# A change to a kernel

A Trainium2 kernel in Tile. Each change is traced through the code before it is run; then its result is given, and at the end why.

## The inputs

From the reference program:

~~~python
D_MODEL = 1024
BATCH = 1
SEQ = 1024
DEPTH = 2
MEM_LEN = 256
N_MIXERS = 3
HEAD_DIM = 64
N_MIX_HEADS = 12
MIX_WIDTH = N_MIX_HEADS * HEAD_DIM
N_MEM_HEADS = 4
MEM_WIDTH = N_MEM_HEADS * HEAD_DIM
OUT_WIDTH = MIX_WIDTH + MEM_WIDTH
Q_BLOCK = 128
MLA_Q_RANK = 256
MLA_KV_RANK = 128
MLA_NOPE_DIM = 64
MLA_ROPE_DIM = 32
MLA_QK_DIM = MLA_NOPE_DIM + MLA_ROPE_DIM
MLA_V_DIM = 64
ROPE_THETA = 10000.0
MOBA_BLOCK = 256
MOBA_TOPK = 3
D_FF = 2816
CONV_WIDTH = 3
EPS = 1e-6
POS_OFFSET_MAX = 1024
FOX_IN = 3 * MIX_WIDTH + N_MIX_HEADS + MEM_WIDTH
MLA_IN = MLA_Q_RANK + MLA_KV_RANK + MLA_ROPE_DIM + MEM_WIDTH
MOBA_IN = 3 * MIX_WIDTH + MEM_WIDTH
kernel_name = 'hybrid_fox_mla_moba_memxattn_convffn'
~~~

The reference program's inputs, by name, type and shape:

~~~text
x: float32 [1, 1024, 1024]
mem: float32 [1, 256, 1024]
positions: int32 [1, 1024]
norm_mix: float32 [2, 1024]
norm_ffn: float32 [2, 1024]
w_out: float32 [2, 1024, 1024]
mem_norm: float32 [1024]
w_mem_kv: float32 [1024, 512]
mem_q_gain: float32 [2, 64]
mem_k_gain: float32 [2, 64]
fox_w_in: float32 [1, 1024, 2572]
fox_b_f: float32 [1, 12]
fox_q_gain: float32 [1, 64]
fox_k_gain: float32 [1, 64]
mla_w_in: float32 [1, 1024, 672]
mla_qa_norm: float32 [1, 256]
mla_kva_norm: float32 [1, 128]
mla_w_q_up: float32 [1, 256, 1152]
mla_w_kv_up: float32 [1, 128, 1536]
mla_q_gain: float32 [1, 96]
mla_k_gain: float32 [1, 96]
moba_w_in: float32 [0, 1024, 2560]
moba_q_gain: float32 [0, 64]
moba_k_gain: float32 [0, 64]
ffn_w_up: float32 [2, 1024, 5632]
ffn_conv_w: float32 [2, 3, 5632]
ffn_conv_b: float32 [2, 5632]
ffn_w_down: float32 [2, 2816, 1024]
~~~

## The kernel

This version passes the check below. Parts that the changes do not touch are left out, as marked.

~~~python
from contextlib import ExitStack
import concourse.bass as bass
import concourse.tile as tile
from concourse import mybir
from concourse._compat import with_exitstack
F32 = mybir.dt.float32
F32R = mybir.dt.float32r
BF16 = mybir.dt.bfloat16
I32 = mybir.dt.int32
AF = mybir.ActivationFunctionType
OP = mybir.AluOpType
AX = mybir.AxisListType.X
PSUM = bass.MemoryType.PSUM
DRAM = bass.MemoryType.DRAM
P = 128
D = 1024
S = 1024
NT = S // P
ND = D // P
MEM = 256
NH = 12
NMH = 4
HD = 64
# ... lines 24 to 26 left out
QK = 96
# ... lines 28 to 44 left out
FULL_GROUPS = [
# ... lines 46 to 62 left out
def hybrid_kernel(ctx: ExitStack, tc: tile.TileContext, A, out):
# ... lines 64 to 67 left out
    def copy(eng, o, i):
        if eng == "a":
            nc.scalar.copy(o, i)
        elif eng == "v":
            nc.vector.tensor_copy(o, i)
        else:
            nc.gpsimd.tensor_copy(o, i)
    def sub(eng, o, a, b):
        (nc.vector if eng == "v" else nc.gpsimd).tensor_tensor(o, a, b, op=OP.subtract)
    def mul(eng, o, a, b):
        (nc.vector if eng == "v" else nc.gpsimd).tensor_tensor(o, a, b, op=OP.mult)
    def split(hi, lo, src, he="a", le="p"):
        copy(he, hi, src)
        sub(le, lo, src, hi.bitcast(F32))
    def mm(o, l, r, start, stop=False):
        nc.tensor.matmul(o, l, r, start=start, stop=stop, skip_group_check=True)
    def mm3(o, terms):
        n = len(terms)
        for i, (l, r) in enumerate(terms):
            nc.tensor.matmul(o, l, r, start=(i == 0), stop=(i == n - 1))
# ... lines 88 to 92 left out
    def psX():
        return psum.tile([P, 512], F32, name="psX", tag="X", bufs=3)
    ps_turn = [0]
    def psB():
        ps_turn[0] = (ps_turn[0] + 1) % 4
        return psX() if ps_turn[0] else psO()
    def open_pool(name, bufs, **kw):
        return tc.alloc_tile_pool(name=name, bufs=bufs, reuse_waits="tile", **kw)
    const = open_pool("const", 1)
    small = open_pool("small", 2)
    dram = tc.alloc_tile_pool(name="dram", bufs=1, space=DRAM)
    x1_d = dram.tile([S, D], F32, name="x1")
    def late(ins):
        return tc.keep_in_program_order(ins)
    def row_bcast(t, src, n):
        late(nc.sync.dma_start(t, bass.AP(tensor=src.tensor, offset=src.offset, ap=[[0, P], [1, n]])))
    ident = const.tile([P, P], F32, name="ident")
    nc.gpsimd.memset(ident, 1.0)
    nc.gpsimd.affine_select(ident, ident, pattern=[[1, P]], compare_op=OP.is_equal, fill=0.0,
                            base=0, channel_multiplier=-1)
# ... lines 113 to 116 left out
    ones1 = const.tile([P, 64], F32, name="ones1")
# ... lines 118 to 149 left out
    def gains():
        rows = small.tile([16, P], F32, name="g_rows", bufs=1)
        nc.vector.memset(rows, 0.0)
        for i, (key, src, n, scale) in enumerate(GAINS):
            late(nc.sync.dma_start(rows[i:i + 1, 0:n], bass.AP(tensor=src.tensor, offset=src.offset, ap=[[0, 1], [1, n]])))
        px = psX()
        nc.tensor.transpose(px[:, 0:16], rows, ident[:16, :16])
        nc.vector.tensor_copy(g_cols, px[:, 0:16])
        for i, (key, src, n, scale) in enumerate(GAINS):
            if scale is not None:
                nc.vector.tensor_scalar(g_cols[:, i:i + 1], g_cols[:, i:i + 1], scale, None, op0=OP.mult)
    def gc(key, n):
        i = GC[key]
        return g_cols[0:n, i:i + 1]
    def rsqrt(ss, n, width):
        v = small.tile([P, 32], F32, name="rs_v")[:, :width]
        y = small.tile([P, 32], F32, name="rs_y", bufs=6)[:, :width]
        t = small.tile([P, 32], F32, name="rs_t")[:, :width]
        nc.vector.tensor_scalar(v, ss, 1.0 / n, EPS, op0=OP.mult, op1=OP.add)
        nc.vector.tensor_scalar(y.bitcast(I32), v.bitcast(I32), -0.5, 1597463007.0, op0=OP.mult, op1=OP.add)
        for i in range(3):
            nc.vector.tensor_tensor(t, y, y, op=OP.mult)
            nc.vector.scalar_tensor_tensor(t, t, -0.5, v, op0=OP.mult, op1=OP.mult)
            nc.vector.scalar_tensor_tensor(y, t, 1.5, y, op0=OP.add, op1=OP.mult)
        return y
    def sumsq(acc, src, n):
        junk = small.tile([P, 1024], BF16, name="junk", bufs=1)
        nc.scalar.activation(junk[:, :n], src, AF.Square, accum_out=acc)
    class Norm:
        def __init__(self, src, gain):
            self.src, self.gain, self.r, self.h = src, gain, {}, {}
        def stats(self, *ts):
            ss = small.tile([P, 4], F32, name="n_ss", bufs=3)
            for i, t in enumerate(ts):
                sumsq(ss[:, i:i + 1], self.src(t), D)
            y = rsqrt(ss[:, :len(ts)], D, len(ts))
            for i, t in enumerate(ts):
                self.r[t] = y[:, i:i + 1]
        def scale(self, t, h):
            nc.vector.scalar_tensor_tensor(h, self.src(t), self.r[t], self.gain, op0=OP.mult, op1=OP.mult)
            self.h[t] = h
        def apply(self, t, hi, lo):
            ps = psS().rearrange("p (c i) -> p c i", c=ND)
            for c in range(ND):
                nc.tensor.transpose(ps[:, c, :], self.h[t][:, c * P:(c + 1) * P], ident)
            copy("a", hi, ps)
            sub("v", lo, ps, hi.bitcast(F32))
    AHEAD = {0: (2, 3), 2: (4, 5), 4: (6, 7)}
    class Pools:
        pass
    pl = Pools()
    pl.turn = 0
    def slot(name="slot", dt=F32):
# ... lines 203 to 208 stand in the diff
    SPAN = {"max2s": (0.0, 0.4), "prep2s": (0.05, 0.5), "early": (0.55, 1.0), "max2m": (0.0, 0.75), "max2": (0.0, 0.75), "prep2": (0.25, 1.0), "prep1": (0.0, 0.25), "max1": (0.25, 0.8)}
    def attention(heads, ahead, offset=0, bg=None):
        def maxpass(h):
            mA = small.tile([P, 12], F32, name="mA")
            def chunk(segs, n, col):
                px = psX()
                width = segs[0][2]
                for qt, k0, nk, off, mc, mw in segs:
                    mm(px[:, off:off + nk], h.max_q(qt), h.max_k(k0, nk), True, True)
                    if mw:
                        mm(px[:, off + mc:off + mc + mw], idb, mQ[:, :mw], False, True)
                nc.vector.tensor_reduce(mA[:, col:col + n],
                                        px[:, :n * width].rearrange("p (a b) -> p a b", a=n), axis=AX, op=OP.max)
            def final():
                if len(h.max_chunks) > 4:
                    nc.vector.tensor_tensor(mA[:, 4:8], mA[:, 4:8], mA[:, 8:12], op=OP.max)
                px = psX()
                nc.tensor.transpose(px[:8, :P], mA[:, 0:8], ident)
                row = small.tile([8, P], F32R, name="mrow")
                nc.vector.tensor_scalar(row, px[:8, :P], -1.0, None, op0=OP.mult)
                nc.sync.dma_start(h.QA[h.mrow:h.mrow + 1, :].bitcast(F32), row.bitcast(F32))
            return [lambda c=c: chunk(*c) for c in h.max_chunks] + [final]
        def score_units(h, g):
            half, parts = h.groups[g]
# ... lines 233 to 246 left out
        def probs(ps, w):
            pf = pl.pf.tile([P, 1024], F32, name="pf")[:, :w]
# ... lines 249 to 259 left out
        def av_units(h, g, ph, plo):
            half, parts = h.groups[g]
            def hi(i):
# ... lines 263 to 265 left out
                c0 = q0 - half * 512
                vh, vl = h.v(kt)
# ... lines 268 to 270 left out
            def lo(i):
                kt, q0, n, off = parts[i]
                c0 = q0 - half * 512
                vh, vl = h.v(kt)
# ... lines 275 to 279 left out
        def evacuate(h, half):
            if half == 0:
                h.oh = slot("oh")
                if h.row % 2 == 0:
                    pl.OT[h.row // 2] = h.oh
                    pl.sum[h.row // 2] = small.tile([16, P], F32, name="sums")
# ... lines 286 to 294 left out
        def norm1(r):
# ... lines 296 to 303 left out
        def norm2(r, half):
            raw = pl.OT[r]
            hs = slice(half * 512, half * 512 + 512)
            px = psX()
# ... lines 308 to 313 left out
        with tc.high_priority(offset=offset):
# ... lines 315 to 322 left out
        pl.mark = []
        for i, h in enumerate(heads):
            pl.mark.append(tc.cur_priority)
            side = []
            def add(pieces, a, b):
                side.extend((a + (b - a) * j / len(pieces), f) for j, f in enumerate(pieces))
            if ahead == 2:
# ... lines 330 to 332 left out
                if i + 2 < n:
                    add(heads[i + 2].prep(), *SPAN["prep2s" if short else "prep2"])
                    rest = maxpass(heads[i + 2])
                    if short:
                        add(rest[:EARLY], *SPAN["early"])
                        rest = rest[EARLY:]
# ... lines 339 to 341 left out
            if bg and i in bg:
                side.extend(bg[i])
            side.sort(key=lambda a: a[0])
            total = sum(2 * len(parts) + 1 for half, parts in h.groups)
            done = 0
            def step(unit):
# ... lines 348 to 350 left out
                while side and side[0][0] * total < done:
                    side.pop(0)[1]()
                tick()
            for g in range(len(h.groups)):
                units = score_units(h, g)
                if len(pend) > 1:
                    hi, lo = av_units(*pend.pop(0))
                    units = (los.pop(0) if los else []) + units + hi
                    los.append(lo)
                for u in units:
                    step(u)
            for f in side:
                f[1]()
        for a in pend:
            hi, lo = av_units(*a)
            for u in los.pop(0) + hi:
                u()
            los.append(lo)
        for lo in los:
            for u in lo:
                u()
        while len(later) > 3:
# ... lines 373 to 387 stand in the diff
        for i in range(4):
            nc.tensor.transpose(px[:n, i * P:(i + 1) * P], src(half * 4 + i), ident)
        hs = slice(half * 512, half * 512 + 512)
        nc.scalar.activation(Th[0:n, hs], px[:n, :], AF.Identity, scale=gcol)
        nc.vector.scalar_tensor_tensor(Tl[tl0:tl1, hs], px[:n, :], gcol, Th[0:n, hs].bitcast(F32),
                                       op0=OP.mult, op1=OP.subtract)
    def dup(dst, src):
        nc.sync.dma_start(dst.bitcast(F32), src.bitcast(F32))
    class FoxHead(Head):
        mrow = 66
        def __init__(self, h, qk, v, cum):
            self.row, self.p, self.pv, self.cum = h, qk, v, cum
        def prep(self):
            self.qk_tiles()
            o = (self.row % 2) * HD
            q, k = self.p
            QA, KA, QB, KB = self.QA, self.KA, self.QB, self.KB
            def qt(half):
                load_T(lambda t: q[:, t * P + o:t * P + o + HD], QA, QB, 0, 64, gc("fox_q", HD), HD, half)
                if half:
                    dup(QB[64:128, :], QA[0:64, :])
            def kt(half):
                if not half:
                    dup(KA[64:66, :], self.cum[self.row:self.row + 1])
                load_T(lambda t: k[:, t * P + o:t * P + o + HD], KA, KB, 64, 128, gc("fox_k", HD), HD, half)
                if half:
                    dup(KB[0:64, :], KA[0:64, :])
            def vs():
                self.vh, self.vl = pl.vtile()
                v = self.pv.rearrange("p (t j) -> p t j", t=NT)[:, :, o:o + HD]
# ... lines 418 to 426 left out
        def passes(self, kt, q0, n):
            ks, qs = slice(kt * P, kt * P + P), slice(q0, q0 + n)
            return [(self.KB[:, ks], self.QB[:, qs]), (self.KA[0:67, ks], self.QA[0:67, qs])]
    class MemHead(FoxHead):
        causal = False
        groups = FULL_GROUPS
        max_chunks = FULL_MAX
        def __init__(self, h, L, mq):
            self.h, self.row, self.L, self.mq = h, NH + h, L, mq
        def prep(self):
            self.qk_tiles()
            h = self.h
            q = self.mq[h // 2]
            o = (h % 2) * HD
            QA, KA, QB, KB = self.QA, self.KA, self.QB, self.KB
            def qt(half):
                load_T(lambda t: q[:, t, o:o + HD], QA, QB, 0, 64, gc(f"mem_q{self.L}", HD), HD, half)
                if half:
                    dup(QB[64:128, :], QA[0:64, :])
            def kt():
                g = gc(f"mem_k{self.L}", HD)
                px = psX()
                for t in range(2):
                    nc.tensor.transpose(px[:64, t * P:(t + 1) * P], kmem[:, t, h * HD:(h + 1) * HD], ident)
                nc.scalar.activation(KA[0:64, :MEM], px[:64, :256], AF.Identity, scale=g)
                nc.vector.scalar_tensor_tensor(KB[64:128, :MEM], px[:64, :256], g, KA[0:64, :MEM].bitcast(F32),
                                               op0=OP.mult, op1=OP.subtract)
                nc.vector.tensor_copy(KA[64:66, :MEM], zero1[64:66, 0:1].to_broadcast([2, MEM]))
                dup(KB[0:64, :MEM], KA[0:64, :MEM])
            return [lambda: qt(0), kt, lambda: qt(1)]
# ... lines 457 to 477 stand in the diff
        def max_k(self, k0, nk):
            return self.KA[0:96, k0:k0 + nk]
        def passes(self, kt, q0, n):
            ks, qs = slice(kt * P, kt * P + P), slice(q0, q0 + n)
            return [(self.KB[0:96, ks], self.QA[0:96, qs]), (self.KA[0:96, ks], self.QB[0:96, qs]),
                    (self.KA[0:97, ks], self.QA[0:97, qs])]
    def qk_tiles(pool, order):
# ... lines 485 to 493 stand in the diff
            with tc.high_priority(offset=0 if half else tc.cur_priority - pl.mark[-EARLY_W]):
# ... lines 495 to 501 stand in the diff
                rest.pop(0)()
            def terms(rs, t):
                ts = slice(t * P, (t + 1) * P)
                return [u for r in rs for u in ((pl.OTs[r][0][:, ts], W[r][:, 0]), (pl.OTs[r][0][:, ts], W[r][:, 1]),
                                                (pl.OTs[r][1][:, ts], W[r][:, 0]))]
            def add(t, pb):
                nc.vector.tensor_tensor(x_sb[:, t, hs], x_sb[:, t, hs], pb, op=OP.add)
                if half == 1:
                    after(t)
            order = pl.order
            t0 = 0
            if half == 0:
                pbs = [psS() for t in range(2)]
                pbs = [p[:, i * 512:i * 512 + 512] for p in pbs for i in range(2)]
                for t in range(4):
                    for i, (l, r) in enumerate(terms(order[:-1], t)):
                        mm(pbs[t], l, r, i == 0)
                    if t == 0:
                        load_x()
                    if t == 1:
                        for f in rest:
                            f()
                for t in range(4):
                    for i, (l, r) in enumerate(terms(order[-1:], t)):
                        mm(pbs[t], l, r, False, i == 2)
                    add(t, pbs[t])
                t0 = 4
            for t in range(t0, NT):
# ... lines 530 to 537 stand in the diff
            self.gain = hx.tile([P, D], F32, name="f_gain", bufs=1)
            row_bcast(self.gain, A["norm_ffn"][L], D)
            self.norm = Norm(lambda t: x_sb[:, t, :], self.gain)
        def ready(self, t):
            self.norm.stats(t)
        def run(self, finish):
            L = self.L
            wu, wd = A["ffn_w_up"][L], A["ffn_w_down"][L]
            rp, wp, hp, fc = open_pool("f_raw", 2), open_pool("f_w", 3), open_pool("f_h", 1), open_pool("f_const", 1)
            cp, gp, dr, dp = open_pool("f_c", 3), open_pool("f_g", 3), open_pool("f_dr", 1), open_pool("f_d", 2)
            cw = fc.tile([P, 4, 2 * NCH], F32, name="cw")
            Th = [hp.tile([P, ND, 512], F32R, name=f"fTh{i}") for i in range(2)]
            Tl = [hp.tile([P, ND, 512], F32R, name=f"fTl{i}") for i in range(2)]
            raws, W, WD, G = {}, {}, {}, {}
            def load_up(c):
                for j in range(2):
                    raw = rp.tile([P, ND, P], F32, name="wu_raw")
                    col = j * DFF + c * P
                    nc.sync.dma_start(raw, wu[:, col:col + P].rearrange("(c p) j -> p c j", p=P))
                    raws[c, j] = raw
            def split_up(c, j):
                w = wp.tile([P, 2, ND, P], F32R, name="wu_w")
                split(w[:, 0], w[:, 1], raws.pop((c, j)), "a", "p")
                W[c, j] = w
            def load_down(c):
                raw = dr.tile([P, D], F32, name="wd_raw")
                nc.sync.dma_start(raw, wd[c * P:(c + 1) * P, :])
                raws[c, 2] = raw
# ... lines 566 to 569 left out
            def taps(c):
# ... lines 571 to 574 left out
                px = psX()
# ... lines 576 to 581 left out
            for t in range(NT):
                self.norm.scale(t, cp.tile([P, D], F32, name="cv"))
# ... lines 584 to 621 left out
            def down(c0, tiles, last):
                cs = (c0, c0 + 1)
                for t in tiles:
                    ts = slice(t * P, (t + 1) * P)
                    for half in range(2):
                        hs = slice(half * 512, half * 512 + 512)
                        pb = psB()
# ... lines 629 to 655 left out
    pl.slots = slots = open_pool("slots", 18)
    pl.OT, pl.sum, pl.rows = {}, {}, {}
    hp, wr, wp = open_pool("h0", 1), open_pool("w0r", 3), open_pool("w0", 10)
    Th, Tl = zip(*((hp.tile([P, ND, P], F32R, name=f"hTh{t}"), hp.tile([P, ND, P], F32R, name=f"hTl{t}"))
                   for t in range(NT)))
    fwin = A["fox_w_in"][0]
    def load_w(c, after=lambda d: None):
        W = []
        n = 256 if c == 6 else 396 if c == 0 else 384
        for d in range(ND):
            after(d)
            rows = fwin[d * P:(d + 1) * P, :]
            if c == 0:
                if d % 2 == 0:
                    two = slot("w0_raw").rearrange("p (c j) -> p c j", c=2)
                    rows = fwin[d * P:(d + 2) * P, :].rearrange("(c p) j -> p c j", p=P)
# ... lines 672 to 687 left out
    def project(W, t):
        n = W[0][0].shape[1]
        pb = psB()
        mm3(pb[:, :n], [u for d in range(ND) for u in ((Th[t][:, d], W[d][0]), (Th[t][:, d], W[d][1]),
                                                       (Tl[t][:, d], W[d][0]))])
        return pb
    xt = [slot("xt") for t in range(NT)]
# ... lines 695 to 703 left out
    def pair(c, W, extra=()):
        extra = list(extra)
        q, k, v = slot("q"), slot("k"), slot("v")
        ss = small.tile([P, NT, 4], F32, name="ss")
# ... lines 708 to 729 left out
        for i, T in ((0, q), (2, k)):
# ... lines 731 to 733 left out
    class Memory:
# ... lines 735 to 742 left out
        def stats(self):
            self.norm.stats(0, 1)
            for t in range(2):
                self.norm.scale(t, self.xm[t])
        def apply(self, t):
            if t == 0:
                self.mT = [[slot("mT", F32R).rearrange("p (c i) -> p c i", c=ND) for t in range(2)] for i in range(2)]
            self.norm.apply(t, self.mT[0][t], self.mT[1][t])
# ... lines 751 to 763 left out
        def finish(self):
            pb = [self.ps[:, t * 512:(t + 1) * 512] for t in range(2)]
            ss = small.tile([P, 2, NMH], F32, name="m_ss", bufs=1)
# ... lines 767 to 777 left out
        def pieces(self):
            return ([lambda t=t: self.apply(t) for t in range(2)] + [lambda c=c: self.products(c) for c in range(ND)] +
                    [self.finish])
    def gates():
# ... lines 782 to 785 left out
        nc.scalar.activation(lf, lf, AF.Tanh, scale=0.5)
# ... lines 787 to 794 left out
        hl = slot("pre_hl", F32R)[:, 0:4 * NT * NH].rearrange("p (u i t h) -> p u i t h", u=2, i=2, t=NT)
# ... lines 796 to 800 left out
        pc = psS()
# ... lines 802 to 806 left out
    def mem_q_norm(ssm, tiles):
        r = rsqrt(ssm.rearrange("p t h -> p (t h)"), HD, 32).rearrange("p (t h) -> p t h", t=NT)
        for i in range(2):
            mqv = tiles[i].rearrange("p t (h d) -> p t h d", h=2)
            mul("p", mqv, mqv, r[:, :, 2 * i:2 * i + 2, None].to_broadcast([P, NT, 2, HD]))
    norm0.scale(0, slot("ht"))
    W = load_w(0, lambda d: norm0.apply(0, Th[0], Tl[0]) if d == 4 else None)
    memory = Memory()
# ... lines 815 to 820 left out
    W = load_w(1)
    pair(1, W, memory.pieces())
    W = load_w(2)
    pair(2, W, [gates, gains])
    W = load_w(3)
    for c in range(3, 6):
        pair(c, W)
        W = load_w(c + 1)
    ssm = small.tile([P, NT, NMH], F32, name="ssm")
    for t in range(NT):
        if t == 2:
            p_last = tc.cur_priority
        pb = project(W, t)
# ... lines 834 to 837 left out
    mem_q_norm(ssm, mq0)
    for p in (wp, wr, hp):
        p.release()
    qkp, vp = open_pool("qk0", 1), open_pool("v0", 3)
    pl.pf, pl.p, pl.nplo = open_pool("pf0", 2), open_pool("p0", 3), 3
    def vtile():
        vh = vp.tile([P, NT, 65], F32R, name="vh")
        vl = vp.tile([P, NT, 64], F32R, name="vl")
        nc.vector.tensor_copy(vh[:, :, 64], ones1[:, 0:NT])
        return vh, vl
    pl.vtile = vtile
    pl.OTs = {}
    def split_out(r):
        hi, lo = slot("oth", F32R), slot("otl", F32R)
        split(hi, lo, pl.OT[r], "a", "v" if r % 2 else "p")
        pl.OTs[r] = (hi, lo)
    pl.split_out = split_out
    qk_tiles(qkp, (1, 2, 0))
    pl.const_rows = 2
    fox = [FoxHead(h, QKV[h // 2][0], QKV[h // 2][1], cum) for h in range(NH)]
    mem = [MemHead(h, 0, mq0) for h in range(NMH)]
    rest = attention(fox + mem, 2, offset=tc.cur_priority - p_last)
    for p in (pl.p, pl.pf, vp, qkp):
        p.release()
    xp = open_pool("x0", 1, side="right")
    hx = open_pool("hx0", 1, side="right")
    x_sb = xp.tile([P, NT, D], F32, name="x_sb")
    ffn = FFN(0, hx)
    def load_x0():
# ... lines 867 to 906 stand in the diff
            nc.vector.tensor_scalar(k, ang, 0.15915494309189535, turn, op0=OP.mult, op1=OP.add)
            nc.vector.tensor_scalar(k, k, MAGIC, None, op0=OP.add)
            nc.vector.tensor_scalar(k, k, MAGIC, None, op0=OP.subtract)
            nc.vector.scalar_tensor_tensor(r, k, -TWO_PI_1, ang, op0=OP.mult, op1=OP.add)
            nc.vector.scalar_tensor_tensor(r, k, -TWO_PI_2, r, op0=OP.mult, op1=OP.add)
            nc.vector.scalar_tensor_tensor(r, k, -TWO_PI_3, r, op0=OP.mult, op1=OP.add)
            if add:
                nc.vector.tensor_scalar(r, r, add, None, op0=OP.add)
            nc.vector.tensor_scalar(r, r, 3.1415925, -3.1415925, op0=OP.min, op1=OP.max)
            nc.scalar.activation(dst, r, AF.Sin)
    def rope(x, n, t0, nt):
# ... lines 918 to 1072 stand in the diff
_INS = ['x', 'mem', 'positions', 'norm_mix', 'norm_ffn', 'w_out', 'mem_norm', 'w_mem_kv', 'mem_q_gain', 'mem_k_gain',
        'fox_w_in', 'fox_b_f', 'fox_q_gain', 'fox_k_gain', 'mla_w_in', 'mla_qa_norm', 'mla_kva_norm', 'mla_w_q_up',
        'mla_w_kv_up', 'mla_q_gain', 'mla_k_gain', 'ffn_w_up', 'ffn_conv_w', 'ffn_conv_b', 'ffn_w_down']
_OUT = ((1, 1024, 1024), 'float32')
def kernel(**inputs):
    import numpy as _np
    import concourse.bacc as _bacc
    import concourse.tile as _tile
    from concourse import mybir as _mybir
    from concourse.bass_utils import run_bass_kernel_spmd as _run
    nc = _bacc.Bacc("TRN2", target_bir_lowering=False, num_devices=1)
    arrays, args = {}, {}
    for name in _INS:
        a = _np.ascontiguousarray(inputs[name])
        arrays[f"in_{name}_dram"] = a
# ... lines 1088 to 1093 left out
~~~

## The check

Each version is built for the chip and then run in the instruction-level simulator with its race detector on. The run must end, and the outputs must be finite and agree with the reference within bounds. A version can fail by a data race, a semaphore race, a deadlock, NaN or inf, wrong values, a read of memory that it has not written, or a refusal by the build. The simulator fills memory that was never written with NaN and refuses most reads of bytes that still belong to an earlier tile. Tile gives a tile its slot at its first write; tiles of one tag take their slots in the order in which the code first writes them, while other ready work may be reordered; a deadlock over slots is found when the kernel is built. The race detector takes semaphore waits and drains, with what follows from them, as order. Queue order serves between TensorE's matmuls and transposes, except in the row-tile case below; on another engine it does not order a compute instruction's write after an earlier compute instruction's read, whatever the distance. It also counts as data races, when nothing orders them, two engines on one PSUM bank and 32-partition quadrant, reads included; two matmuls from different row tiles of one tiling mode into one bank and quadrant; and two Pool instructions in which different Q7 cores both read or both write the same 16 partitions, the cores being counted from each operand's start partition. A wait on an engine's compute instruction covers its earlier compute instructions. Most reads of SBUF or PSUM bytes last written under another tensor's name are refused, padding included.

## Change 1, to the kernel above

~~~diff
--- before.py
+++ after.py
@@ -203,6 +203,7 @@
         return pl.slots.tile([P, 1024], dt, name=name, tag="slot")
     LATER = (8, 20, 22)
     EARLY = 6
+    GEND = 0.1
     HELD = 8
     EARLY_W = 1
     EV = "v"
@@ -373,15 +374,16 @@
             tick()
         return [a[1] for a in sorted(later, key=lambda a: a[0])]
     class Head:
+        L = 0
         o = {}
         causal = True
         groups = CAUSAL_GROUPS
         max_chunks = CAUSAL_MAX
         def qk_tiles(self):
             self.QA, self.KA, self.QB, self.KB = pl.qk[pl.nqk % len(pl.qk)]
-            if pl.nqk < len(pl.qk):
+            if pl.nqk < len(pl.qk) or (self.L and not self.causal):
                 for T, a, b in ((self.QA, 64, 67), (self.KA, 64, 67), (self.KA, 96, 97))[:pl.const_rows]:
-                    copy("v", T[a:b, :], ones1[a:b, 0:1].to_broadcast([b - a, S]))
+                    copy("p" if self.L else "v", T[a:b, :], ones1[a:b, 0:1].to_broadcast([b - a, S]))
             pl.nqk += 1
     def load_T(src, Th, Tl, tl0, tl1, gcol, n, half):
         px = psX()
@@ -457,21 +459,22 @@
         def v(self, kt):
             return VHm[:, kt, self.h], VLm[:, kt, self.h]
     class MlaHead(Head):
+        L = 1
         mrow = 96
         def __init__(self, h):
             self.row = h
         def prep(self):
             self.qk_tiles()
-            i = self.row % 3
+            i = self.row % 2
             QA, KA, QB, KB = self.QA, self.KA, self.QB, self.KB
-            grp = pl.grp[self.row // 3]
+            grp = pl.grp[self.row // 2]
             def kt(half):
                 load_T(lambda t: grp.k[:, t, i, :], KA, KB, 0, QK, gc("mla_k", QK), QK, half)
             def qt(half):
                 load_T(lambda t: grp.q[:, t, i, :], QA, QB, 0, QK, gc("mla_q", QK), QK, half)
             return [lambda: kt(0), lambda: qt(0), lambda: kt(1), lambda: qt(1)]
         def v(self, kt):
-            grp, i = pl.grp[self.row // 3], self.row % 3
+            grp, i = pl.grp[self.row // 2], self.row % 2
             return grp.vh[:, kt, i], grp.vl[:, kt, i]
         def max_q(self, qt):
             return self.QA[0:96, qt * P:(qt + 1) * P]
@@ -485,9 +488,7 @@
         pl.qk, pl.nqk = [None] * len(order), 0
         for i in order:
             pl.qk[i] = [pool.tile([P, S], F32R, name=f"{nm}{i}") for nm in ("QA", "KA", "QB", "KB")]
-    def out_proj(L, load_x, after, rest):
-        raws, wp = open_pool("wo_r", 2), open_pool("wo", 12)
-        first = True
+    def out_proj(L, load_x, after, rest, raws, new_w):
         for half in range(2):
             hs = slice(half * 512, half * 512 + 512)
             W = {}
@@ -495,7 +496,7 @@
                 for i, r in enumerate(pl.order):
                     raw = raws.tile([P, 512], F32, name="wo_raw")
                     nc.sync.dma_start(raw, A["w_out"][L, r * P:(r + 1) * P, hs])
-                    w = wp.tile([P, 2, 512], F32R, name="wo_w")
+                    w = new_w(half, i).tile([P, 2, 512], F32R, name="wo_w")
                     split(w[:, 0], w[:, 1], raw, "a", "p" if i % 2 else "v")
                     W[r] = w
             if half == 0:
@@ -530,8 +531,6 @@
                 pb = psB()
                 mm3(pb, terms(order, t))
                 add(t, pb)
-        wp.release()
-        raws.release()
     class FFN:
         def __init__(self, L, hx):
             self.L = L
@@ -867,40 +866,56 @@
         for t in range(NT):
             nc.sync.dma_start(x_sb[:, t, :], x_d[t * P:(t + 1) * P, :])
     pl.order = list(range(8))
-    out_proj(0, load_x0, ffn.ready, rest)
+    raws, wp = open_pool("wo_r", 2), open_pool("wo", 12)
+    out_proj(0, load_x0, ffn.ready, rest, raws, lambda half, i: wp)
+    wp.release()
+    raws.release()
     slots.release()
     l0.release()
-    ffn.run(lambda t: nc.sync.dma_start(x1_d[t * P:(t + 1) * P, :], x_sb[:, t, :]))
+    p_fin = []
+    def spill(t):
+        nc.sync.dma_start(x1_d[t * P:(t + 1) * P, :], x_sb[:, t, :])
+        p_fin.append(tc.cur_priority)
+    ffn.run(spill)
     hx.release()
-    pl.slots = slots = open_pool("slots1", 9)
-    pl.OT, pl.sum, pl.rows = {}, {}, {}
+    xp.release()
     l1 = open_pool("l1", 1)
-    LTh = l1.tile([P, 3, S], F32R, name="LTh")
-    LTl = l1.tile([P, 3, S], F32R, name="LTl")
     kr = l1.tile([P, NT, 32], F32, name="kr")
     cos = l1.tile([P, NT, 16], F32, name="cos")
     sin = l1.tile([P, NT, 16], F32, name="sin")
-    wr, wp, hp = open_pool("w1r", 3), open_pool("w1", 8), open_pool("h1", 1)
-    Th, Tl = zip(*((hp.tile([P, ND, P], F32R, name=f"h1Th{t}"), hp.tile([P, ND, P], F32R, name=f"h1Tl{t}"))
-                   for t in range(NT)))
+    w1, hp, xtp, latp = open_pool("w1", 8), open_pool("h1", 3), open_pool("xt1", 4), open_pool("lat", 4)
+    pl.slots = slots = open_pool("slots1", 9, side="right")
+    pl.OT, pl.sum, pl.rows = {}, {}, {}
+    lt = open_pool("lt", 1, side="right")
+    LTh = lt.tile([P, 3, S], F32R, name="LTh")
+    LTl = lt.tile([P, 3, S], F32R, name="LTl")
+    tmp, gw = open_pool("tmp", 2, side="right"), open_pool("gw", 1, side="right")
+    gpools, vpools = [open_pool("gA", 1, side="right")], [open_pool("vA", 1, side="right")]
     mwin = A["mla_w_in"][0]
-    def load_w1(c0, n):
+    wq, wkv = A["mla_w_q_up"][0], A["mla_w_kv_up"][0]
+    N1, N2 = 416, 256
+    def early(p):
+        return tc.high_priority(offset=max(tc.cur_priority - p, 0))
+    def xt1():
+        return xtp.tile([P, D], F32, name="xt1")
+    with early(p_fin[0]):
+        gain1 = xtp.tile([P, D], F32, name="gain1", tag="gain1", bufs=1)
+        row_bcast(gain1, A["norm_mix"][1], D)
         W = []
         for d in range(ND):
-            raw = wr.tile([P, 384], F32, name="w1_raw")
-            nc.sync.dma_start(raw[:, :n], mwin[d * P:(d + 1) * P, c0:c0 + n])
-            w = wp.tile([P, 2, 384], F32R, name="w1_w")
-            split(w[:, 0, :n], w[:, 1, :n], raw[:, :n], "a", "p")
-            W.append((w[:, 0, :n], w[:, 1, :n]))
-        return W
+            raw = xt1()
+            nc.sync.dma_start(raw[:, :N1 + N2], mwin[d * P:(d + 1) * P, :])
+            w = w1.tile([P, 2, N1 + N2], F32R, name="w1_w")
+            split(w[:, 0], w[:, 1], raw[:, :N1 + N2], "a", "p")
+            W.append(w)
     def angles():
-        tmp = slot("ang")
+        t_ = tmp.tile([P, 768], F32, name="ang", tag="t")
         pos_i = small.tile([P, NT], I32, name="pos_i", bufs=1)
         src = A["positions"]
         nc.scalar.dma_start(pos_i, bass.AP(tensor=src.tensor, offset=src.offset, ap=[[1, P], [P, NT], [1, 1]]))
         pos = small.tile([P, NT], F32, name="pos", bufs=1)
         nc.vector.tensor_copy(pos, pos_i)
-        ang, k, r = (tmp[:, i * 128:(i + 1) * 128].rearrange("p (t i) -> p t i", t=NT) for i in range(3))
+        ang, k, r = (t_[:, i * 128:(i + 1) * 128].rearrange("p (t i) -> p t i", t=NT) for i in range(3))
         for i in range(16):
             nc.vector.tensor_scalar(ang[:, :, i], pos, INV_FREQ[i], None, op0=OP.mult)
         for dst, turn, add in ((sin, 0.0, 0.0), (cos, 0.25, 1.5707963267948966)):
@@ -918,155 +933,222 @@
         x1, x2 = x[..., 0:16], x[..., 16:32]
         c = cos[:, t0:t0 + nt, None, :].to_broadcast([P, nt, n, 16])
         s = sin[:, t0:t0 + nt, None, :].to_broadcast([P, nt, n, 16])
-        tmp = slot("rope")[:, :4 * nt * n * 16].rearrange("p (j t n d) -> p j t n d", j=4, t=nt, n=n)
-        mul("v", tmp[:, 0], x1, c)
-        mul("p", tmp[:, 1], x2, s)
-        mul("v", tmp[:, 2], x1, s)
-        mul("p", tmp[:, 3], x2, c)
-        sub("v", x1, tmp[:, 0], tmp[:, 1])
-        nc.vector.tensor_tensor(x2, tmp[:, 2], tmp[:, 3], op=OP.add)
-    gain1 = slot("gain1")
-    row_bcast(gain1, A["norm_mix"][1], D)
-    norm1 = Norm(lambda t: x_sb[:, t, :], gain1)
-    W = load_w1(0, 384)
-    angles()
-    norm1.stats(0)
-    norm1.stats(1)
-    lat = None
-    ssl = small.tile([P, 2, NT], F32, name="ssl", bufs=1)
-    for t in range(NT):
-        norm1.scale(t, slot("h1t"))
-        norm1.apply(t, Th[t], Tl[t])
-        if t in AHEAD:
-            norm1.stats(*AHEAD[t])
-        if lat is None:
-            lat = [slot("lat").rearrange("p (t j) -> p t j", t=NT) for c in range(3)]
-        pb = project(W, t)
-        for c in range(3):
-            copy("v" if c else "a", lat[c][:, t, :], pb[:, c * P:(c + 1) * P])
-        sumsq(ssl[:, 0, t:t + 1], pb[:, 0:256], 256)
-        sumsq(ssl[:, 1, t:t + 1], pb[:, 256:384], 128)
-    xp.release()
-    W = load_w1(384, 288)
-    rl = [rsqrt(ssl[:, 0], 256, NT), rsqrt(ssl[:, 1], 128, NT)]
-    mq1 = [slot("mq1").rearrange("p (t j) -> p t j", t=NT) for i in range(2)]
-    ssm = small.tile([P, NT, NMH], F32, name="ssm")
-    for t in range(NT):
-        pb = project(W, t)
-        copy("v", kr[:, t, :], pb[:, 0:32])
-        for i in range(2):
-            copy("v", mq1[i][:, t, :], pb[:, 32 + i * P:32 + (i + 1) * P])
-        for h in range(NMH):
-            sumsq(ssm[:, t, h:h + 1], pb[:, 32 + h * HD:32 + (h + 1) * HD], HD)
-        px = psX()
-        for c in range(3):
-            nc.vector.tensor_scalar(lat[c][:, t, :], lat[c][:, t, :], rl[c // 2][:, t:t + 1], None, op0=OP.mult)
-            nc.tensor.transpose(px[:, c * P:(c + 1) * P], lat[c][:, t, :], ident)
-        for c, g in enumerate(("qa0", "qa1", "kva")):
-            o = LTh[:, c, t * P:(t + 1) * P]
-            nc.scalar.activation(o, px[:, c * P:(c + 1) * P], AF.Identity, scale=gc(g, P))
-            nc.vector.scalar_tensor_tensor(LTl[:, c, t * P:(t + 1) * P], px[:, c * P:(c + 1) * P], gc(g, P),
-                                           o.bitcast(F32), op0=OP.mult, op1=OP.subtract)
-    mem_q_norm(ssm, mq1)
-    rope(kr[:, :, None, :], 1, 0, NT)
-    for p in (hp, wp, wr):
-        p.release()
-    qkp = open_pool("qk1", 1)
-    pl.pf, pl.p, pl.nplo = open_pool("pf1", 2), open_pool("p1", 3), 2
-    gp, gw, vp = open_pool("g1", 2), open_pool("gw", 1), open_pool("v1", 2)
-    qk_tiles(qkp, (0, 1))
-    pl.const_rows = 3
-    wq, wkv = A["mla_w_q_up"][0], A["mla_w_kv_up"][0]
-    pl.grp = {}
+        y = tmp.tile([P, 768], F32, name="rope", tag="t")[:, :4 * nt * n * 16].rearrange(
+            "p (j t n d) -> p j t n d", j=4, t=nt, n=n)
+        mul("v", y[:, 0], x1, c)
+        mul("p", y[:, 1], x2, s)
+        mul("v", y[:, 2], x1, s)
+        mul("p", y[:, 3], x2, c)
+        sub("v", x1, y[:, 0], y[:, 1])
+        nc.vector.tensor_tensor(x2, y[:, 2], y[:, 3], op=OP.add)
     class Group:
         def __init__(self, g):
             self.g = g
             pl.grp[g] = self
         def begin(self):
             g = self.g
-            raw = slot("g_raw")[:, :960]
-            nc.sync.dma_start(raw[:, 0:576].rearrange("p (c j) -> p c j", c=2),
-                              wq[:, g * 288:(g + 1) * 288].rearrange("(c p) j -> p c j", p=P))
-            nc.sync.dma_start(raw[:, 576:960], wkv[:, g * 384:(g + 1) * 384])
-            self.w = gw.tile([P, 2, 960], F32R, name="g_w")
+            raw = tmp.tile([P, 768], F32, name="g_raw", tag="t")[:, :640]
+            nc.sync.dma_start(raw[:, 0:384].rearrange("p (c j) -> p c j", c=2),
+                              wq[:, g * 192:(g + 1) * 192].rearrange("(c p) j -> p c j", p=P))
+            nc.sync.dma_start(raw[:, 384:640], wkv[:, g * 256:(g + 1) * 256])
+            self.w = gw.tile([P, 2, 640], F32R, name="g_w")
             split(self.w[:, 0], self.w[:, 1], raw, "a", "p")
-            self.q = gp.tile([P, NT, 3, QK], F32, name="gq")
-            self.k = gp.tile([P, NT, 3, QK], F32, name="gk")
-            self.vh = vp.tile([P, NT, 3, 65], F32R, name="g_vh")
-            self.vl = vp.tile([P, NT, 3, 64], F32R, name="g_vl")
-            nc.vector.tensor_copy(self.vh[:, :, :, 64], ones1[:, 0:24].rearrange("p (a b) -> p a b", a=NT))
-            self.ss = small.tile([P, 2, NT, 3], F32, name="g_ss", bufs=1)
-        def project(self, t):
-            ts = slice(t * P, (t + 1) * P)
+            gp, vp = gpools[g % 2], vpools[min(g % 3, 1)]
+            self.q = gp.tile([P, NT, 2, QK], F32, name="gq")
+            self.k = gp.tile([P, NT, 2, QK], F32, name="gk")
+            self.vh = vp.tile([P, NT, 2, 65], F32R, name="g_vh")
+            self.vl = vp.tile([P, NT, 2, 64], F32R, name="g_vl")
+            nc.vector.tensor_copy(self.vh[:, :, :, 64], ones1[:, 0:16].rearrange("p (a b) -> p a b", a=NT))
+            self.ss = small.tile([P, 2, NT, 2], F32, name="g_ss", bufs=2)
+        def project(self, u):
             wh, wl = self.w[:, 0], self.w[:, 1]
-            pq = psX()
-            mm3(pq[:, :288], [u for c in range(2) for u in
-                              ((LTh[:, c, ts], wh[:, c * 288:c * 288 + 288]),
-                               (LTh[:, c, ts], wl[:, c * 288:c * 288 + 288]),
-                               (LTl[:, c, ts], wh[:, c * 288:c * 288 + 288]))])
-            copy("a", self.q[:, t].rearrange("p h d -> p (h d)"), pq[:, :288])
-            pk = psX()
-            mm3(pk[:, :384], [(LTh[:, 2, ts], wh[:, 576:960]), (LTh[:, 2, ts], wl[:, 576:960]),
-                              (LTl[:, 2, ts], wh[:, 576:960])])
-            kv = pk[:, :384].rearrange("p (h d) -> p h d", h=3)
-            copy("a", self.k[:, t, :, 0:64], kv[:, :, 0:64])
-            copy("a", self.vh[:, t, :, 0:64], kv[:, :, 64:128])
-            sub("v", self.vl[:, t], kv[:, :, 64:128], self.vh[:, t, :, 0:64].bitcast(F32))
+            t2 = slice(2 * u, 2 * u + 2)
+            pq, pk = psX(), psX()
+            for i in range(2):
+                ts = slice((2 * u + i) * P, (2 * u + i + 1) * P)
+                mm3(pq[:, i * 192:(i + 1) * 192],
+                    [m for c in range(2) for m in
+                     ((LTh[:, c, ts], wh[:, c * 192:c * 192 + 192]), (LTh[:, c, ts], wl[:, c * 192:c * 192 + 192]),
+                      (LTl[:, c, ts], wh[:, c * 192:c * 192 + 192]))])
+            copy("a", self.q[:, t2].rearrange("p t h d -> p (t h d)"), pq[:, :384])
+            for i in range(2):
+                ts = slice((2 * u + i) * P, (2 * u + i + 1) * P)
+                mm3(pk[:, i * 256:(i + 1) * 256], [(LTh[:, 2, ts], wh[:, 384:640]), (LTh[:, 2, ts], wl[:, 384:640]),
+                                                   (LTl[:, 2, ts], wh[:, 384:640])])
+            kv = pk.rearrange("p (t h d) -> p t h d", t=2, h=2)
+            copy("a", self.k[:, t2, :, 0:64], kv[:, :, :, 0:64])
+            copy("a", self.vh[:, t2, :, 0:64], kv[:, :, :, 64:128])
+            sub("v", self.vl[:, t2], kv[:, :, :, 64:128], self.vh[:, t2, :, 0:64].bitcast(F32))
+        def squares(self, i):
+            ts = slice(i * 4, i * 4 + 4)
+            for j, T, n in ((0, self.k, 64), (1, self.q, QK)):
+                sq = tmp.tile([P, 768], F32, name="sq", tag="t")[:, :8 * n].rearrange("p (t h d) -> p t h d", t=4, h=2)
+                mul("p", sq, T[:, ts, :, 0:n], T[:, ts, :, 0:n])
+                nc.vector.tensor_reduce(self.ss[:, j, ts], sq, axis=AX, op=OP.add)
         def rotate(self, i):
-            ts = slice(i * 4, i * 4 + 4)
-            nc.gpsimd.tensor_copy(self.k[:, ts, :, 64:96], kr[:, ts, None, :].to_broadcast([P, 4, 3, 32]))
-            rope(self.q[:, ts, :, 64:96], 3, i * 4, 4)
-        def squares(self, i):
-            for j, T in ((0, self.k), (1, self.q)):
-                for u in range(2):
-                    a = i * 4 + u * 2
-                    sq = slot("sq")[:, :576].rearrange("p (t h d) -> p t h d", t=2, h=3)
-                    mul("p", sq, T[:, a:a + 2], T[:, a:a + 2])
-                    nc.vector.tensor_reduce(self.ss[:, j, a:a + 2], sq, axis=AX, op=OP.add)
-        def scale(self, j):
-            T = (self.k, self.q)[j]
-            r = rsqrt(self.ss[:, j].rearrange("p t h -> p (t h)"), QK, 24).rearrange("p (t h) -> p t h", t=NT)
+            rope(self.q[:, i * 4:i * 4 + 4, :, 64:96], 2, i * 4, 4)
+        def scale_k(self):
+            nc.vector.tensor_tensor(self.ss[:, 0], self.ss[:, 0], ss_kr[:, :, None].to_broadcast([P, NT, 2]), op=OP.add)
+            r = self.norm(0)
             for i in range(2):
-                v = T[:, i * 4:(i + 1) * 4]
-                mul("v", v, v, r[:, i * 4:(i + 1) * 4, :, None].to_broadcast([P, 4, 3, QK]))
+                ts = slice(i * 4, i * 4 + 4)
+                v = self.k[:, ts, :, 0:64]
+                mul("v", v, v, r[:, ts, :, None].to_broadcast([P, 4, 2, 64]))
+                mul("p", self.k[:, ts, :, 64:96], kr[:, ts, None, :].to_broadcast([P, 4, 2, 32]),
+                    r[:, ts, :, None].to_broadcast([P, 4, 2, 32]))
+        def norm(self, j):
+            return rsqrt(self.ss[:, j].rearrange("p t h -> p (t h)"), QK, 16).rearrange("p (t h) -> p t h", t=NT)
+        def scale_q(self):
+            r = self.norm(1)
+            for i in range(2):
+                v = self.q[:, i * 4:(i + 1) * 4]
+                mul("v", v, v, r[:, i * 4:(i + 1) * 4, :, None].to_broadcast([P, 4, 2, QK]))
         def pieces(self):
             p = [self.begin]
             for i in range(2):
-                p += [lambda t=t: self.project(t) for t in range(i * 4, i * 4 + 4)]
-                p += [lambda i=i: self.rotate(i), lambda i=i: self.squares(i)]
-            return p + [lambda: self.scale(0), lambda: self.scale(1)]
-    heads = [MemHead(h, 1, mq1) for h in range(NMH)] + [MlaHead(h) for h in range(NH)]
-    groups = [Group(g) for g in range(4)]
+                p += [lambda u=u: self.project(u) for u in range(i * 2, i * 2 + 2)]
+                p += [lambda i=i: self.squares(i), lambda i=i: self.rotate(i)]
+            return p + [self.scale_k, self.scale_q]
+    pl.grp = {}
+    groups = [Group(g) for g in range(6)]
+    first = groups[0].pieces()
+    xt = {}
+    def load_t(t):
+        xt[t] = xt1()
+        nc.sync.dma_start(xt[t], x1_d[t * P:(t + 1) * P, :])
+    norm1 = Norm(lambda t: xt[t], gain1)
+    Th, Tl, lat = {}, {}, {}
+    ssl = small.tile([P, 2, NT], F32, name="ssl", bufs=1)
+    ss_kr = small.tile([P, NT], F32, name="ss_kr", bufs=1)
+    ssm = small.tile([P, NT, NMH], F32, name="ssm")
+    mq1 = [slot("mq1").rearrange("p (t j) -> p t j", t=NT) for i in range(2)]
+    def h1(t):
+        Th[t], Tl[t] = hp.tile([P, ND, P], F32R, name="h1Th"), hp.tile([P, ND, P], F32R, name="h1Tl")
+        norm1.apply(t, Th[t], Tl[t])
+    def project1(t, a, n):
+        pb = psB()
+        mm3(pb[:, :n], [u for d in range(ND) for u in ((Th[t][:, d], W[d][:, 0, a:a + n]),
+                                                       (Th[t][:, d], W[d][:, 1, a:a + n]),
+                                                       (Tl[t][:, d], W[d][:, 0, a:a + n]))])
+        return pb
+    def latents(t0):
+        r = [rsqrt(ssl[:, i, t0:t0 + 2], n, 2) for i, n in enumerate((256, 128))]
+        for t in (t0, t0 + 1):
+            px = psX()
+            for i, (a, b) in enumerate(((0, 256), (256, 384))):
+                nc.vector.tensor_scalar(lat[t][:, a:b], lat[t][:, a:b], r[i][:, t - t0:t - t0 + 1], None, op0=OP.mult)
+            for c, g in enumerate(("qa0", "qa1", "kva")):
+                pc = px[:, c * P:(c + 1) * P]
+                nc.tensor.transpose(pc, lat[t][:, c * P:(c + 1) * P], ident)
+                o = LTh[:, c, t * P:(t + 1) * P]
+                nc.scalar.activation(o, pc, AF.Identity, scale=gc(g, P))
+                nc.vector.scalar_tensor_tensor(LTl[:, c, t * P:(t + 1) * P], pc, gc(g, P), o.bitcast(F32),
+                                               op0=OP.mult, op1=OP.subtract)
+    for t in range(3):
+        with early(p_fin[t]):
+            load_t(t)
+            norm1.stats(t)
+            if t < 2:
+                norm1.scale(t, xt[t])
+            if t == 0:
+                h1(0)
+    angles()
+    for t in range(NT):
+        if t + 2 < NT:
+            norm1.scale(t + 2, xt[t + 2])
+        if t + 1 < NT:
+            h1(t + 1)
+        if t + 3 < NT:
+            load_t(t + 3)
+            norm1.stats(t + 3)
+        pb = project1(t, 0, N1)
+        lat[t] = latp.tile([P, 384], F32, name="lat")
+        copy("a", lat[t], pb[:, 0:384])
+        sumsq(ssl[:, 0, t:t + 1], pb[:, 0:256], 256)
+        sumsq(ssl[:, 1, t:t + 1], pb[:, 256:384], 128)
+        copy("v", kr[:, t, :], pb[:, 384:416])
+        sumsq(ss_kr[:, t:t + 1], pb[:, 384:416], 32)
+        if t % 2 == 0 and t:
+            latents(t - 2)
+            if t == 2:
+                first.pop(0)()
+            first.pop(0)()
+        pb = project1(t, N1, N2)
+        for i in range(2):
+            copy("v", mq1[i][:, t, :], pb[:, i * P:(i + 1) * P])
+        for h in range(NMH):
+            sumsq(ssm[:, t, h:h + 1], pb[:, h * HD:(h + 1) * HD], HD)
+        if t == 5:
+            first.pop(0)()
+            first.pop(0)()
+    latents(6)
+    mem_q_norm(ssm, mq1)
+    rope(kr[:, :, None, :], 1, 0, NT)
+    for f in first:
+        f()
+    for p in (latp, xtp, hp, w1):
+        p.release()
+    pl.pf, pl.p, pl.nplo = open_pool("pf1", 2), open_pool("p1", 3), 3
+    gB, vB, qkp = open_pool("gB", 1), open_pool("vB", 2), open_pool("qk1", 1)
+    gpools.append(gB)
+    vpools.append(vB)
+    qk_tiles(qkp, (0, 1))
+    pl.const_rows = 3
+    ORDER = [12, 13, 14, 15, 0, 1, 2, 3, 4, 5, 6, 7, 8, 9, 10, 11]
+    at = {r: i for i, r in enumerate(ORDER)}
+    heads = [MemHead(r - NH, 1, mq1) if r >= NH else MlaHead(r) for r in ORDER]
     bg = {}
-    for g, (a, n) in enumerate(((0, 2.8), (3, 2.8), (6, 2.8), (9, 2.8))):
-        p = groups[g].pieces()
-        for j, f in enumerate(p):
-            i, x = divmod(a + n * j / len(p), 1.0)
+    def spread(pieces, a, b):
+        for j, f in enumerate(pieces):
+            i, x = divmod(a + (b - a) * j / len(pieces), 1.0)
             bg.setdefault(int(i), []).append((x, f))
-    pl.split_out = lambda r: None
+    for g in range(1, 6):
+        spread(groups[g].pieces(), at[2 * g - 3] if g > 1 else 0, at[2 * g] - 1 - GEND)
+    ready, late_pools = [], []
+    pl.OTs = {}
+    pl.split_out = ready.append
+    def split_out(r):
+        n = len(pl.OTs)
+        if n < 4:
+            hl = late_pools[0].tile([P, 2, S], F32R, name="ot")
+            hl = hl[:, 0], hl[:, 1]
+        else:
+            hl = slot("oth", F32R), slot("otl", F32R)
+        split(hl[0], hl[1], pl.OT[r], "a", "v" if n % 2 else "p")
+        pl.OTs[r] = hl
+    def turn_over():
+        for p in (vpools[0], gpools[0], gw, tmp, lt):
+            p.release()
+        late_pools.extend((open_pool("ot1", 4, side="right"), open_pool("wo1_r", 2, side="right"),
+                           open_pool("wo1", 4, side="right")))
+        def flush():
+            pl.split_out = split_out
+            for r in ready[5:]:
+                split_out(r)
+        more = [lambda i=i: split_out(ready[i]) for i in range(5)] + [flush]
+        later_bg.extend(more)
+    later_bg = []
+    t0 = at[10] - 1
+    bg.setdefault(t0, []).append((0.0, turn_over))
+    for j in range(6):
+        i, x = divmod(t0 + 0.1 + 0.28 * j, 1.0)
+        bg.setdefault(int(i), []).append((x, lambda: later_bg.pop(0)()))
+    pl.order = [6, 7, 0, 1, 2, 3, 4, 5]
     rest = attention(heads, 1, bg=bg)
-    for p in (vp, gw, gp, pl.p, pl.pf, qkp, l1):
+    for p in (qkp, vB, gB, pl.p, pl.pf, l1):
         p.release()
-    op_ = open_pool("ot1", 8)
-    xp = open_pool("x1", 1, side="right")
-    hx = open_pool("hx1", 1, side="right")
+    xp = open_pool("x1", 1)
+    hx = open_pool("hx1", 1)
     x_sb = xp.tile([P, NT, D], F32, name="x_sb1")
     ffn = FFN(1, hx)
-    pl.order = [6, 7, 0, 1, 2, 3, 4, 5]
-    pl.OTs = {}
-    def split_out(r):
-        hl = op_.tile([P, 2, S], F32R, name="ot")
-        split(hl[:, 0], hl[:, 1], pl.OT[r], "a", "v" if r % 2 else "p")
-        pl.OTs[r] = (hl[:, 0], hl[:, 1])
-    for r in pl.order[:-1]:
-        split_out(r)
-    pl.split_out = split_out
     def load_x1():
         for t in range(NT):
             nc.sync.dma_start(x_sb[:, t, :], x1_d[t * P:(t + 1) * P, :])
-    out_proj(1, load_x1, ffn.ready, rest)
-    op_.release()
-    slots.release()
+    wB = open_pool("wo2", 8)
+    op_, raws, wA = late_pools
+    out_proj(1, load_x1, ffn.ready, rest, raws, lambda half, i: wA if (half == 0) == (i < 4) else wB)
+    for p in (wB, wA, raws, op_, slots):
+        p.release()
     ffn.run(lambda t: nc.sync.dma_start(out_d[t * P:(t + 1) * P, :], x_sb[:, t, :]))
     for p in (hx, xp, dram, small, const):
         p.release()
~~~

### Trace

1. The hunks, in order.
 - `GEND = 0.1`: a scheduling constant.
 - `Head.L = 0`, `MlaHead.L = 1`. `qk_tiles` also fills the constant rows when `self.L and not self.causal`, and in layer 1 through `copy("p", ...)`. It touches partitions 64:67 of QA and KA, and 96:97 of KA.
 - `MlaHead`: groups of two rows instead of three.
 - `out_proj`: takes `raws` and `new_w` from the caller.
 - Between layers: `spill` records `p_fin`, `xp` is released, and x1 is reloaded from DRAM.
 - Layer 1 pools: l1, w1, h1, xt1, lat on the left; slots1, lt, tmp, gw, gA, vA on the right.
 - `Group`: 192 and 256 columns, new `squares`, `scale_k`, `norm`, `scale_q`.
 - Projection loop: tiles of 416 and 256 columns, `latents` in pairs.
 - Attention: new `ORDER`, `spread`, `turn_over`, late pools ot1, wo1_r, wo1; then x1, hx1, wo2.

2. Pool stacks. Right side opens slots1, lt, tmp, gw, gA, vA; `for p in (vpools[0], gpools[0], gw, tmp, lt)` releases vA, gA, gw, tmp, lt, the reverse order. Left: latp, xtp, hp, w1 reverse their opening, and qkp, vB, gB, p, pf, l1 do too. At the end wB, then on the right wA, raws, op_, slots. All are last-in first-out.

3. Space, KiB per partition. Right: 36 + 24 + 6 + 5 + 12 + 8.1 = 91.1. Left in the projection: l1 2, w1 42, h1 24, xt1 20, lat 6, in all 94. In attention the left has l1 2, pf 8, g 12, v 16.2, qk 32 and the p pool, whose tile lines are left out. With 4 KiB tiles that is 24, giving 94.2. The old layer held 36 + 26 + 32 + 8 + 20 + 36 + 7.5 + 24.2, about 189.7, against about 185 now. There is no growth. The late pools take 32 + 4 + 16 = 52 of the 55.1 freed.

4. Group indices. `wq[:, g*192:...]` is two heads of 96, and 6×192 = 1152 = 12×96; `wkv` is 2×128, and 6×256 = 1536. Raw holds 2×192 + 256 = 640. `tmp` has 768: rope uses 4·4·2·16 = 512, kr's rope 4·8·1·16 = 512, `sq` 8·96 = 768, `ang` 384. In PSUM, pq uses 384 columns and pk 512, both within one bank. The second `mm3` start in the bank clears only bits, and the first group is complete by then, so its data stays, as the Trainium skill's PSUM page states.

5. Does squaring before rotation lose anything? Rotation keeps the sum over the pair, so q's sum is the same. `scale_k` adds `ss_kr`, taken from `pb[:, 384:416]` before rope, and multiplies the rotated `kr` by the same r. Correct.

6. First group against latents. At t=2: `latents(0)`, begin, project(0) on tiles 0 and 1. At t=4: `latents(2)`, project(1). At t=5: squares(0), rotate(0), after `angles()`. At t=6: `latents(4)`, project(2). After the loop come `latents(6)`, kr's rope, and the rest. Every read follows its write.

7. xt1 has four slots. The eight W raws come first, then xt 0 to 2. At trip t `load_t(t+3)` needs the slot of xt[t-1], whose last read is `h1(t-1)`, traced earlier. `lat` has four and at most three are live when `latents` runs. `rs_y` has six; two from `latents` plus pending norm rows stay below that. x1_d is a DRAM tile, so load after spill is tracked. No cycle shows.

8. Lifetimes in attention. gA: group 4 begins at head 9, and row 5's prep ran during head 8. gB: group 5 begins at 11, row 7's prep ran in 10. vB: group 4 at 9 takes group 1's slot (heads 6, 7), group 5 at 11 takes group 2's (heads 8, 9). vA: group 3 at 7 takes group 0's (heads 4, 5). Group 5 ends by 14 − 1 − 0.1 = 12.9 and `turn_over` is at 13.0, when row 9's prep from gA (12.0 to 12.25) is done. Closed.

9. Slots. At head 13 the raw outputs held are 6, 7, 0, 1, 2, 3, 4, seven of nine. Four splits go to ot1 and free four. At the worst point, splitting the last pair, three finished pairs hold 6, one raw 1, the new hi and lo 2: nine of nine. It fits. `ready[4]` is pair 2, complete after head 9 plus lag, well before 14.22.

10. `new_w`: half 0 puts i<4 in wA and the rest in wB; half 1 reverses. wB needs 8 and has 8; wA's second use waits for half 0's matmuls, which need nothing from half 1. No cycle.

11. The constant rows. `copy("p" if self.L else "v", T[a:b, :], ones1[a:b, 0:1].to_broadcast([b - a, S]))` now runs on Pool for layer 1's memory heads. Both operands are in SBUF, so Pool may access them. `ones1` is written under its own name, and the later zeroing of KA[64:66] on Vector is a tracked overwrite. Values stay right: rows 64 and 65 of K become zero, row 66 stays one, and row 96 one for the later heads.

12. Which Q7 core touches those partitions? By the check, cores are counted from each operand's start partition. The copy at 64:67 has core 0 reading and writing partitions 64 to 66; the copy at 96:97 has core 0 on 96. A Pool instruction over [P, ...] from partition 0 has core 4 on 64–79 and core 6 on 96–111. The other Pool work printed nearby is of that kind: `mem_q_norm`'s `mul("p", ...)`, `scale_k`'s `mul("p", self.k...)`, `squares`, and `split` of the g_w weights. Those pairs have different cores on the same 16 partitions, which the check counts as a data race, both-read included.

13. Is there a wait between such a pair? Heads 0 and 1 are prepared around group 0's scaling and group 1's `begin`; heads 2 and 3 fill their rows during heads 1 and 2, with group 1's pieces spread from 0 to 4.9. The `squares` product writes `tmp` from `self.k`; it shares no byte with QA, KA or `ones1`, so no data dependency asks for a wait in either direction. Before the copy for heads 2 and 3, the waits it can need include those on the readers of the old QA and KA rows; those do not follow from the most recent Pool product. The Trainium skill's GPSIMD page says consecutive Pool instructions are not a barrier between the cores: a core starts the next one when its own share ends. So queue order does not close the pair.

14. Could ordering come anyway? A Pool instruction after the copy could wait on something that itself follows the copy, such as a matmul of that head, but the next weight split or square has no such need. The printed lines never put a Pool copy at a nonzero start partition before: the old code used Vector here, and `dup` uses DMA. Whether the builder adds a wait for core conflicts without shared bytes is not shown, and that is the remaining doubt.

15. Weighing. Indices, slots, releases and lifetimes close, and the tightest, nine slots of nine, closes by step 9. The open place is step 12's Pool copies at partitions 64 and 96 beside full-height Pool instructions with no dependency. The forecast is a data race found by the detector at those copies, with the values otherwise right.

Verdict before the run: it fails with a data race (chance of passing: 38 in 100).

### Result

The version passed the check.

## Why change 1 passed

A near version read memory that it had not written, or went out of bounds:

~~~text
RuntimeError: Attempt to read data for sbuf tensor LTh_11036 (id: 1179) accessed memory that's potentially conflicting with
  - wd_raw_10750 (line 562, id: 1171)
~~~

From that version to this one:

~~~diff
--- before.py
+++ after.py
@@ -1079,5 +1079,5 @@
         for h in range(NMH):
             sumsq(ssm[:, t, h:h + 1], pb[:, h * HD:(h + 1) * HD], HD)
-        if t in (5, 7):
+        if t == 5:
             first.pop(0)()
             first.pop(0)()
~~~

The place that could most easily break is the early start of group 0 inside the projection loop. `project(u)` multiplies the `LTh` and `LTl` columns of tiles 2u and 2u+1, so it must be traced after `latents(2 * u)`; dependencies follow the order in which the code issues accesses. The columns that each piece reads come from the printed code.

`first` holds `begin`, `project(0)`, `project(1)`, `squares(0)`, `rotate(0)`, `project(2)`, `project(3)` and four more. In this version t = 2 pops two pieces after `latents(0)`, t = 4 pops `project(1)` after `latents(2)`, `if t == 5:` pops `squares(0)` and `rotate(0)`, and t = 6 pops `project(2)` after `latents(4)`. `project(3)` waits for `for f in first:`, below `latents(6)`.

With `if t in (5, 7):` trip 7 also pops `project(3)` and `squares(1)`, before `latents(6)` has written columns 768 to 1023. Those columns still hold bytes from the first FFN, and the message says so: `LTh_11036` conflicts with `wd_raw_10750`. The message does not name the reading instruction; `project(3)` is the one piece popped at trip 7 that reads `LTh`, and the changed line moves no other reader of it. On a chip that read would take stale bytes; not run.

The trace in hindsight. Steps 13 and 15 went wrong; step 12 counts the cores rightly, and step 14 states the doubt. From `copy("p" if self.L else "v", T[a:b, :], ...)` at partitions 64 and 96, step 13 inferred that sharing no bytes means no wait, and step 15 made that the forecast. It assumed, without a printed line, that the builder orders Pool instructions by shared bytes only. Step 14 admits that this is not shown, and the kernel leaves its semaphores to the builder. The core rule itself is sound, and the hazard is real on trn2. The clean run shows that the detector found no unordered pair; which wait or order supplies that is not printed.

Step 6 was right: it paired each `project` with its `latents` and closed the risk that the near version meets. It should have been named as the riskiest access.

A small rounding slip in step 3: the two `vB` slots take 16.125 KiB, so the sum is 94.1, not 94.2. Nothing rests on it.

To carry over. When pieces of later work are popped from a list inside a producing loop, write out which piece each trip pops and check that the columns it reads were written earlier in the code. Without a printed line, do not forecast a race from the belief that the builder leaves a core conflict unordered.
